# A change to a kernel

A Trainium2 kernel in raw Bass. Each change is traced through the code before it is run; then its result is given, and at the end why.

## The inputs

From the reference program:

~~~python
D_MODEL = 1024
BATCH = 1
SEQ = 512
DEPTH = 2
N_MEM = 256
N_MIXERS = 2
N_A = (DEPTH + 1) // 2
N_B = DEPTH // 2
MIX_WIDTH = D_MODEL
MEM_HEADS = 4
MEM_HEAD_DIM = MIX_WIDTH // 4 // MEM_HEADS
MEM_WIDTH = MEM_HEADS * MEM_HEAD_DIM
MIXER_WIDTH = MIX_WIDTH - MEM_WIDTH
GLA_HEADS = 4
GLA_DV = MIXER_WIDTH // GLA_HEADS
GLA_DK = GLA_DV // 2
GLA_HK = GLA_HEADS * GLA_DK
GLA_GATE_RANK = 16
GLA_GATE_TAU = 16.0
GLA_CHUNK = 64
GLA_IN = 2 * GLA_HK + MIXER_WIDTH + GLA_GATE_RANK + MEM_WIDTH + MIX_WIDTH
DIL_GROUPS = ((128, 1), (512, 4), (2048, 16))
DIL_HEADS = 6
DIL_HEAD_DIM = MIXER_WIDTH // DIL_HEADS
DIL_IN = len(DIL_GROUPS) * 3 * MIXER_WIDTH + MEM_WIDTH + MIX_WIDTH
ROPE_THETA = 500000.0
ROPE_DIM = DIL_HEAD_DIM // 4
NORM_EPS = 1e-6
CTX_LEN = 256
GRID_W = 64
HG_WIDTH = D_MODEL // 2
HG_DIM = 128
HG_HEADS = HG_WIDTH // HG_DIM
CHUNK = 64
DA_WIDTH = D_MODEL // 4
DA_HEADS = 4
DA_V = DA_WIDTH // DA_HEADS
DA_QK = DA_V // 2
Q_BLOCK = 128
FT_GROUPS = 4
def setup_inputs(seed=0):
    out = dict(first_inputs(seed))
    for name, value in second_inputs(seed + 1).items():
        if name != "x":
            out[name + "_2"] = value
    return out
def setup_inputs(seed=0):
    import zlib
    import numpy as np
    out = dict(_drawn_inputs(seed))
    spreads = {}
    factors = {'mem_norm_w': 8.0,
     'norm_w': 2.813,
     'b_gate': 2.694,
     'gla_norm_w': 5.505,
     'norm_g_2': 3.02,
     'hg_lb_logits_2': 8.0,
     'hg_onorm_2': 8.0,
     'da_subln_2': 8.0}
    for name, (base, spread) in spreads.items():
        noise = np.random.default_rng([zlib.crc32(name.encode()), seed]).standard_normal(out[name].shape)
        drawn = base * np.exp(spread * noise) if base else spread * noise
        out[name] = __import__('jax').numpy.asarray(drawn.astype(out[name].dtype))
    for name, factor in factors.items():
        out[name] = (out[name] * factor).astype(out[name].dtype)
    return out
~~~

## The kernel

This version passes the check below. Parts that the changes do not touch are left out, as marked.

~~~python
import math
import itertools
from collections import Counter
from contextlib import ExitStack
import numpy as np
import concourse.bass as bass
from concourse import mybir
F32 = mybir.dt.float32
F32R = mybir.dt.float32r
BF16 = mybir.dt.bfloat16
U16 = mybir.dt.uint16
ALU = mybir.AluOpType
# ... lines 13 to 35 left out
def shape_tables():
# ... lines 37 to 77 left out
    for r in (4, 16):
        off = np.where((qq - ss) % r == 0, 0, neg)
        dg = np.where(((qq - ss) % r == 0) & (ss <= qq), 0, neg)
        out.append(np.concatenate([off, off, off, dg], 1))
# ... lines 82 to 89 left out
class Plan:
    def __init__(self):
        self.steps, self.count = [], Counter()
    def add(self, kind, *key):
        self.count[kind] += 1
        self.steps.append((kind, self.count[kind], key))
        return self.count[kind]
# ... lines 97 to 131 left out
def interleave(jobs, width):
    live, jobs = [], list(jobs)
    while live or jobs:
        while jobs and len(live) < width:
            live.append(jobs.pop(0))
# ... lines 137 to 176 left out
def build(nc, A, out, dump=None):
    with ExitStack() as ctx:
# ... lines 179 to 229 left out
        def vec(name, at_=0, n=8):
            return VEC[:, VO[name] + at_:VO[name] + at_ + n]
# ... lines 232 to 245 left out
        P = Plan()
# ... lines 247 to 269 left out
        def proj(out_, pairs, chunk, need, until, copies, free=()):
# ... lines 271 to 274 left out
            p.n = P.count["pj1"]
            if chunk:
                wuntil[chunk.slot] = (("pj", p.n),)
            for eng, *_ in copies:
                count = copies_a if eng == "a" else copies_d
                count[0] += 1
                p.done.append(("pj_" + eng, count[0]))
# ... lines 282 to 322 left out
        def dump_now(name, ap):
            if dump is not None:
                fence()
                P.add("dump", dump(name, ap), ap, P.count["fence"])
# ... lines 327 to 392 left out
        def project_out(BRv, nb, tiles, gain, extra, wout, copy_to, need=None, after=None, taken=()):
# ... lines 394 to 397 left out
            def turned(i):
                points = []
                for a in range(0, nb, 4):
# ... lines 401 to 411 left out
                    points.append(t.done)
# ... lines 413 to 467 left out
        def prepare(H, begin=True):
            K, V, nt, b = H.K, H.V, H.nt, H.b
            for d, (k, lg, rev, order) in enumerate(H.dirs):
# ... lines 471 to 485 left out
                for a in range(0, nt, 4):
# ... lines 487 to 490 left out
                    got.append(("hp_v", m))
# ... lines 492 to 499 left out
            for g0 in range(0, len(H.steps), per):
# ... lines 501 to 504 left out
                for s_, (a, d) in enumerate(some):
# ... lines 506 to 508 left out
                    H.state[d]["last"] = ("hp_u", m)
# ... lines 510 to 515 left out
        def levels_begin(H, at_):
            i = H.outs[at_]
# ... lines 518 to 522 left out
        def levels_weigh(H, at_):
            i = H.outs[at_]
# ... lines 525 to 534 left out
        def levels_reduce(H, i):
            H.am[i] = []
            for d in range(len(H.dirs)):
# ... lines 538 to 545 left out
                H.am[i].append((ja, Am, ("hl_r", n)))
# ... lines 547 to 555 left out
        def recur(H):
            late = None
            for at_, i in enumerate(H.outs):
                levels_multiply(H, i)
                end = (late, *output(H, late)) if late is not None else None
                if at_ + 1 < len(H.outs):
                    levels_begin(H, at_ + 1)
# ... lines 563 to 567 left out
                if at_ + 1 < len(H.outs):
                    levels_weigh(H, at_ + 1)
# ... lines 570 to 576 left out
        n = P.count["fence"]
# ... lines 578 to 581 left out
        for b_ in range(4):
            r.until[b_] = (("norm_m", 2 * P.count["norm2"]),)
# ... lines 584 to 635 left out
        P.add("ld", "dm", DM, A["k_const"][:, CW["dil"][0]:CW["dil"][1]], P.count["fence"], ())
# ... lines 637 to 647 left out
        sall, sall_until = PS[:, 0:3, :], [(("norm_m", 2 * P.count["norm2"]),)]
        lring.until[0] = sall_until[0]
        qk_done, qk_until = {}, [(), ()]
        def head_project(h):
# ... lines 652 to 654 left out
            for s_ in range(3):
                w = load([(128 * gg, 128, wb[:, 2304 * gg + 768 * s_ + 128 * h:2304 * gg + 768 * s_ + 128 * h + 128])
                          for gg in range(3)], 8, 384)
                for i in range(4):
# ... lines 659 to 679 left out
                    def late(sg=sg, jg=jg, n=n, s_=s_, i=i):
# ... lines 681 to 687 left out
                        done.append(tring.until[j][0])
# ... lines 689 to 692 left out
        def head_attend(h):
            QK, V_ = qkT[h % 2], VV[h % 2]
            for i in range(4):
                n0, n1 = (1 if i == 0 else 2), i + 1
                while SB.full() or PTb.full():
                    yield
                a = Att()
                a.ns = [n0, n1, n1]
                a.nk = n0 + 2 * n1
                js, a.p, a.p_until = SB.take()
                jt, a.t, a.t_until = PTb.take()
                a.qk = [(QK[:, 0, 128 * i:128 * i + 128], QK[:, 3, 128 * (i + 1 - n0):128 * (i + 1)]),
                        (QK[:, 1, 128 * i:128 * i + 128], QK[:, 4, 0:128 * n1]),
                        (QK[:, 2, 128 * i:128 * i + 128], QK[:, 5, 0:128 * n1])]
                a.need, a.s_until = qk_done[h], sall_until[0]
                P.add("da_s", a)
                yield
                n = P.add("da_x", a)
                sall_until[0] = (("da_k", 3 * n),)
                yield
                yield
                groups = []
                for lo in range(0, a.nk, 4):
                    hi = min(a.nk, lo + 4)
                    j, tb, until = tring.take()
                    eng = eng_of(lo // 4)
                    turn_counts["t" + eng] += 1
                    m = P.add("da_t", a, n, lo, hi, tb, until, eng)
                    tring.done(j, ("da_c" + eng, turn_counts["t" + eng]))
                    groups.append(tring.until[j][0])
                SB.done(js, ("da_t", m))
                yield
                a.v = []
                for gg in range(3):
                    a.v += [V_[:, i + 1 - a.ns[gg] + j, 128 * gg:128 * gg + 128] for j in range(a.ns[gg])]
                j, ob, until = oring.take()
                m = P.add("da_o", a, n, groups, ob, until, BR2[:, i, 128 * h:128 * h + 128])
                oring.done(j, ("da_f", m))
                PTb.done(jt, ("da_o", m))
            qk_until[h % 2] = (("da_o", m),)
        gates = gate_job(lambda c: wb[:, 7168 + 512 * c:7168 + 512 * c + 512], lring, th)
        interleave([head_project(0)], 1)
        for h in range(6):
            if h < 5:
                together(head_attend(h), head_project(h + 1), 1)
            else:
                for _ in head_attend(h):
                    next(gates, None)
        fence()
        PB2 = Ring(*[SBs[i][:, 256 * j:256 * j + 256] for i in range(2) for j in range(2)])
        PT2 = Ring(*[PTbs[i][:, 256 * j:256 * j + 256] for i in range(2) for j in range(2)])
        interleave([gates] + mem_jobs(1, QM2, BR2, PB2, PT2, banks(0, 1, 2), banks(5, 6), banks(7)), 5)
        fence()
        gated = gates_applied(BR2)
        project_out(BR2, 8, range(4), lambda k: None, None, A["w_out"][1], add_x, gated)
        fence()
        dump_now("x2", X)
        FW = AR[:, 0:1024]
        P.add("ld", "fw", FW, A["final_norm_w"].rearrange("(o n) -> o n", o=1).broadcast_to([128, 1024]), P.count["fence"], ())
        for i in range(4):
            P.add("fnorm", i)
        fence()
        dump_now("x3", X)
        def residual_rows(ar, l, j, gc):
            GV = ar.get(2048).rearrange("p (c n) -> p c n", c=2)
            cl = ar.get(16)
            dg = [ar.get(128) for _ in range(2)]
            for who in range(2):
                P.add("rr_c", cl[:, 8 * who:8 * who + 8], modcol(l, j, who), gc)
                for half in range(2):
                    P.add("rr", GV[:, who, 512 * half:512 * half + 512], cl[:, 8 * who + 4 * half:8 * who + 4 * half + 4], dg, P.count["rr_c"])
            return GV, [("rr_d", (P.count["rr"] + 1) // 2), ("rr_a", P.count["rr"] // 2)]
        def scale_cols(ar, l, j, gc):
            cols = [ar.get(8) for _ in range(2)]
            for who in range(2):
                n = P.add("cols", cols[who], modcol(l, j, who), gc)
            return cols, ("cols", n)
        def add_normed(y, i, GV, need):
            P.add("an", y, xt(i), GV[:, 0 if i < 4 else 1, :], need)
        arp = con("arope").rearrange("p (c i a n) -> p c i a n", c=2, i=4, a=2)
        cs64 = con("cs64")
        RATE, FILL, MODS = ((0.7, 1.15, 1.15, 1), (0.7, 1.15, 1.15, 1)), ((0.4, 0.75), (0, 0.9)), (0.9, 0.6, 0.6, 0.9)
# ... lines 775 to 812 stand in the diff
            w2 = A["w_in_2"][l]
            gc = lambda j: gcol(l, j)
            ar = Arena()
            BR = ar.get(6 * 768).rearrange("p (i n) -> p i n", i=6)
            FTT = ar.get(2 * 768).rearrange("p (f n) -> p f n", f=2)
            base = ar.at
            cols, cneed = scale_cols(ar, l, 1, gc(0))
            th = norms([Norm(xt(i), [HT3], 128 * i, cols[i // 4], modcol(l, 0, i // 4), [cneed, *xneed]) for i in range(6)])
            U = ar.get(6 * 256).rearrange("p (i n) -> p i n", i=6)
            QKT = ar.get(4 * 768).rearrange("p (f n) -> p f n", f=4)
            DV = ar.get(6 * 256).rearrange("p (i n) -> p i n", i=6)
            PAs, PTds = [ar.get(1536) for _ in range(2)], [ar.get(768) for _ in range(2)]
            early_at = ar.at
            SG, RT = Ring(*[ar.get(512) for _ in range(2)]), Ring(*[ar.get(1024) for _ in range(2)])
            PQ = ar.get(2 * 2 * 512).rearrange("p (c f n) -> p c f n", c=2, f=2)
            lring, tring = banks(0, 1, 2, 3), banks(4, 5)
            for b_ in range(4):
                lring.until[b_] = (("norm_m", 2 * P.count["norm2"]),)
            w = load(w2[:, 2560:3072], 8, 512)
            for i in range(6):
                js, sg, sg_until = SG.take()
                p = tok(hk, i, w, 0, 512, lring, th, sg, "a", free=sg_until)
                ready = p.done[0]
                if i < 4:
                    jr, rt, rt_until = RT.take()
                    n = P.add("rope_a", sg, rt, i, ready, rt_until)
                    RT.done(jr, ("rope_a", n))
                    ready = ("rope_a", n)
                j, tb, until = tring.take()
                eng = eng_of(i)
                turn_counts["q" + eng] += 1
                n = P.add("qturn", [sg[:, 128 * f:128 * f + 128] for f in range(4)], tb, until, ready, QKT[:, :, 128 * i:128 * i + 128], eng, ())
                SG.done(js, ("qturn_p", n))
                tring.done(j, ("qturn_" + eng, turn_counts["q" + eng]))
            w = load(w2[:, 3072:3584], 8, 512)
            for i in range(6):
                tok(hk, i, w, 0, 256, lring, th, DV[:, i, :], eng_of(i))
            for i in range(nt):
                tok(hk, i, w, 256, 256, lring, th, U[:, i, :], eng_of(i))
            fence()
            pq_until = ()
            for who, (n, name, tiles0, off) in enumerate(((T, "k_dft", 0, 0), (TC, "k_dftc", 4, 512))):
                if who and not both:
                    continue
                kt = n // 128
                tabs = [load_flat(A[name][:, c * kt * n:(c + 1) * kt * n], kt * n) for c in range(2)]
                ready = []
                for c in range(2):
                    v = k3(tabs[c].view, kt)
                    for f in range(2):
                        j, bk, until = lring.take()
                        p = proj_now(bk[:, 0:n], [(U[:, tiles0 + k, 128 * f:128 * f + 128], v[:, k, :]) for k in range(kt)], tabs[c], [], until,
                                     [(eng_of(f), PQ[:, c, f, 0:n], bk[:, 0:n], None)], pq_until)
                        lring.done(j, *p.done)
                        ready += p.done
                for f in range(2):
                    j, bk, until = tring.take()
                    p = proj_now(bk[:, 0:n], [(cs64[:, 128 * c:128 * c + 128], PQ[:, c, f, 0:n]) for c in range(2)], None, ready, until,
                                 [(eng_of(f), FTT[:, f, off:off + n], bk[:, 0:n], None)])
                    tring.done(j, *p.done)
                pq_until = (("pj", p.n),)
            fence()
            n = P.count["fence"]
            P.add("ld", "spill", XSP[:, 0:4096], X, n, ())
            spilled[0] += 16
            if both:
                P.add("ld", "spill", XSP[:, 4096:6144], XC, n, ())
                spilled[0] += 16
            ends, ar.at = ar.size, base
            sets = []
            for b_ in range(2):
                def get(n, b_=b_):
                    if b_:
                        return X[:, 768 * n:768 * n + 768] if n < 5 else XC[:, 768 * (n - 5):768 * (n - 4)]
                    return EX[:, 768 * n:768 * n + 768] if n < 5 else ar.get(768)
                t6 = [get(n) for n in range(7)]
                sets.append((t6[0], t6[1:3], t6[3:5], t6[5].rearrange("p (i n) -> p i n", i=6), t6[6].rearrange("p (i n) -> p i n", i=6)))
            set_until = [(), (("spill", spilled[0]),)]
            early, beside = Arena(at=early_at), Arena(at=ar.at, size=early_at)
            def late(cols):
# ... lines 893 to 900 left out
            for h in range(4):
# ... lines 902 to 906 left out
                heads.append(H)
            def project(h, prep=iter(()), prr=prr, slot=None, w2=w2, both=both, l=l, sets=sets, heads=heads, th=th, set_until=set_until):
# ... lines 909 to 935 left out
                n = P.count["hg"]
# ... lines 937 to 940 left out
                H.need += [("hl", P.count["hl"]), ("hg_k", n), ("hq", nq)] + ([] if both else [("qzero", P.count["qzero"])])
# ... lines 942 to 952 left out
                H.gneed = ("hv", P.count["hv"])
                yield from prep
            def main(h, heads=heads, set_until=set_until):
                yield from recur(heads[h])
                set_until[h % 2] = (("hoe", P.count["hoe"]), ("ho", P.count["ho"]), ("hl_p", P.count["hl2"]), ("hl_q", P.count["hl2"]))
            filling = itertools.chain(project(0), prepare(heads[0], False), project(1))
            due = [0]
            def fill(i, filling=filling, due=due, l=l):
                due[0] += FILL[l][i < 4]
                while due[0] >= 1:
                    due[0] -= 1
                    next(filling, None)
            attention_stage(l, [4, 5, 0, 1, 2, 3] if both else [0, 1, 2, 3], QKT, DV, BR, PAs, PTds, SQ, fill)
# ... lines 966 to 978 left out
            n = P.count["fence"]
# ... lines 980 to 1076 left out
            at_ = 2
            for kind, b, c in sched:
                if kind != "act" and at_ < len(work):
                    convert(*work[at_])
                    at_ += 1
# ... lines 1082 to 1108 left out
        P.add("store", P.count["fence"])
        def pe_program(e):
# ... lines 1111 to 1195 left out
            def ho(n, H, i, bk, until):
# ... lines 1197 to 1200 left out
                for d in range(len(H.dirs)):
                    if i in H.state[d]["at"]:
                        e.wait_ge(*H.state[d]["at"][i])
                        e.wait_ge(*H.q_ready[d][1])
                        pairs.append((H.q_ready[d][0][0:H.K, 128 * i:128 * i + 128], H.state[d]["sp"][:, i, :]))
# ... lines 1206 to 1230 left out
            def df_s(n, a):
# ... lines 1232 to 1236 left out
                m.then_inc(sem("df_s"))
            def df_t(n, a):
                e.wait_ge("df_w", n)
# ... lines 1240 to 1243 left out
                m.then_inc(sem("df_t"))
# ... lines 1245 to 1268 left out
            return dict(setup=setup, fence=fence, norm2=norm2, pj0=pj0, pj1=pj1, ma_s=ma_s, ma_t=ma_t, ma_o=ma_o, turn=turn_, mod_m=mod_m, mod_t=mod_t,
                        gl=gl, hp3=hp3, hp4=hp4, hl3=hl3, ho=ho, qturn=qturn, da_s=da_s, da_t=da_t, da_o=da_o, rr=rr, df_s=df_s,
                        df_t=df_t, df_o=df_o, up=up, dn=dn, dump=dumped(e))
        def act_program(e):
            def rstd(st, n, count, name, v):
                e.wait_ge(name, v)
                e.activation(st[:, n:2 * n], st[:, 0:n], ACT.Ln, scale=1.0 / count, bias=eps).then_inc(sem(name))
# ... lines 1276 to 1391 left out
            def df_x(n, a):
                st = stat(36, 8, n)
                e.wait_ge("df_t", n - 2)
# ... lines 1395 to 1399 left out
            def df_t(n, a):
                e.wait_ge("df_t", n)
# ... lines 1402 to 1437 left out
            return dict(setup=setup, fence=fence, norm1=norm1, norm2=norm2, pj1=pj1, ma_x=ma_x, ga=ga, turn=turn_, gl=gl, hp1=hp1, hp3=hp3,
                        hl1=hl1, ho=ho, qturn=qturn, da_x=da_x, da_t=da_t, fnorm=fnorm, rr=rr, an=an, df_x=df_x, df_t=df_t, df_q=df_q,
                        hg=hg, hq=hq, hl=hl, hv=hv, cv=cv, gt=gt, gt_end=gt_end, dump=dumped(e))
        def dve_program(e):
# ... lines 1442 to 1715 left out
            def df_x(n, a):
                st = stat(36, 8, n)
                e.wait_ge("df_s", n)
# ... lines 1719 to 1723 left out
            def df_w(n, a):
# ... lines 1725 to 1731 left out
                stt(p0, p0, st[:, 4:5], p1, ALU.mult, ALU.subtract).then_inc(sem("df_w"))
# ... lines 1733 to 1741 left out
            def df_f(n, a):
# ... lines 1743 to 1775 left out
            return dict(setup=setup, fence=fence, norm1=norm1, norm2=norm2, pj1=pj1, ma_x=ma_x, ma_t=ma_t, ma_f=ma_f, ga=ga, turn=turn_, mod_0=mod_0, mod_h=mod_h, mod_d=mod_d,
                        gl=gl, hp1=hp1, hp2=hp2, hp5=hp5, hl1=hl1, hl2=hl2, hl4=hl4, hoe=hoe, rope_d=rope_d, rope_a=rope_a, qturn=qturn,
                        da_x=da_x, da_t=da_t, da_o=da_o, fnorm=fnorm, rr_c=rr_c, rr=rr, cols=cols, an=an, df_x=df_x, df_w=df_w, df_o=df_o, df_q=df_q,
                        df_f=df_f, qzero=qzero, hg=hg, cv=cv, gt=gt, gt_end=gt_end, dn=dn, dump=dumped(e))
# ... lines 1780 to 1796 left out
        def sp_program(e):
# ... lines 1798 to 1814 left out
            def store(n, fences):
# ... lines 1816 to 1818 left out
                e.wait_ge("dump", 16 * P.count["dump"])
# ... lines 1820 to 1872 left out
~~~

## The check

Each version is built for the chip and then run in the instruction-level simulator with its race detector on. The run must end, and the outputs must be finite and agree with the reference within bounds. A version can fail by a data race, a semaphore race, a deadlock, NaN or inf, wrong values, a read of memory that it has not written, or a refusal by the build. The simulator fills memory that was never written with NaN and refuses most reads of bytes that still belong to an earlier tile.

## Change 1, to the kernel above

~~~diff
--- before.py
+++ after.py
@@ -775,38 +775,40 @@
         xneed = [("xc", 16)]
         spilled = [0]
         def attention_stage(l, tiles, QKT, DV, BR, PAs, PTds, SQ, fill):
-            def finish(a):
-                P.add("df_t", a)
-                fill(a.i)
+            def product(a):
                 P.add("df_o", a)
                 if a.h == 3:
                     P.add("df_q", a, SQ)
-            last, ended = None, None
+            jobs = []
             for i in tiles:
                 for h in range(4):
                     a = Att()
                     a.i, a.h, a.l = i, h, l
                     a.spans, a.k0, a.nk = ([(0, 512), (512, 768)], 0, 6) if i < 4 else ([(512, 768)], 4, 2)
-                    n = P.count["df_s"]
+                    n = len(jobs)
                     a.p, a.t = PAs[n % 2], PTds[n % 2]
                     f, o = h // 2, (h % 2) * 64
                     a.q = [QKT[o + 32 * m:o + 32 * m + 32, f, 128 * i:128 * i + 128] for m in range(2)]
                     a.k = [QKT[o + 32 * m:o + 32 * m + 32, 2 + f, :] for m in range(2)]
                     a.v = [DV[:, a.k0 + j, 64 * h:64 * h + 64] for j in range(a.nk)]
                     a.o, a.rows = BR[:, i, 512 + 64 * h:576 + 64 * h], BR[:, i, 512:768]
-                    P.add("df_s", a)
-                    P.add("df_x", a)
-                    fill(i)
-                    P.add("df_w", a)
-                    if last:
-                        finish(last)
-                    fill(i)
-                    if ended:
-                        P.add("df_f", ended)
-                    ended = last if last and last.h == 3 else None
-                    last = a
-            finish(last)
-            P.add("df_f", last)
+                    jobs.append(a)
+            for at_ in range(len(jobs) + 2):
+                if at_ < len(jobs):
+                    P.add("df_s", jobs[at_])
+                    P.add("df_x", jobs[at_])
+                fill(jobs[min(at_, len(jobs) - 1)].i)
+                if at_ >= 2:
+                    product(jobs[at_ - 2])
+                    fill(jobs[at_ - 2].i)
+                if 1 <= at_ <= len(jobs):
+                    P.add("df_t", jobs[at_ - 1])
+                if at_ < len(jobs):
+                    P.add("df_w", jobs[at_])
+                if at_ >= 3 and jobs[at_ - 3].h == 3:
+                    P.add("df_f", jobs[at_ - 3])
+                fill(jobs[min(at_, len(jobs) - 1)].i)
+            P.add("df_f", jobs[-1])
         for l in range(2):
             both = l == 0
             nt = 6 if both else 4
~~~

### Trace

Step 1. Hunk inventory, in diff order.
- `finish(a)` becomes `product(a)`. It keeps `df_o` and `df_q`, and loses `df_t` and a `fill`.
- `last, ended` becomes the list `jobs`.
- `n = P.count["df_s"]` becomes `n = len(jobs)`. This selects `PAs[n % 2]` and `PTds[n % 2]`.
- The adds move from the tile loop into `for at_ in range(len(jobs) + 2)`. The order there is `df_s, df_x, fill, product(at-2), fill, df_t(at-1), df_w(at), df_f(at-3), fill`.
- The tail is `df_f(jobs[-1])`.
- Touched, among others: PAs, PTds, the `stat(36, 8, n)` columns, the PSUM banks of `df_s`/`df_t`/`df_o`, SQ, BR columns 512:768, and semaphores `df_s`, `df_t`, `df_w`. No new buffer or operand appears.

Step 2. Buffer parity. Layer 0 has 6 tiles times 4 heads = 24 jobs. Layer 1 has 4 times 4 = 16. At layer 1 the old index starts from `P.count["df_s"]` = 24 and the new one from 0. Both are even, so each job gets the slot it had. Handler counts run from 1, so job k has count k+1 in each of `df_s`, `df_x`, `df_t`, `df_w` and `df_o`, and layer 1 starts at 25 for each of them.

Step 3. Does each kind run once per job, in job order? Take layer 0.
- at=0: df_s0, df_x0, df_w0.
- at=1: df_s1, df_x1, df_t0, df_w1.
- at=2: df_s2, df_x2, df_o0, df_t1, df_w2.
- at=12: df_s12, df_x12, df_o10, df_t11, df_w12.
- at=23: df_s23, df_x23, df_o21, df_t22, df_w23.
- at=24: df_o22, df_t23.
- at=25: df_o23, df_q23.

`1 <= at_ <= len(jobs)` gives df_t for 0..23, and `at_ >= 2` gives df_o for 0..23. df_f falls at at=6 (job 3), 10, 14, 18 and 22 (job 19). Job 23 would need at=26, outside the range, so the tail adds it exactly once. df_q falls at at=5, 9, ..., 25, each before its df_f. Counts for all handlers remain aligned.

Step 4. P buffers. ACT df_x has `e.wait_ge("df_t", n - 2)`, and PE df_t ends `m.then_inc(sem("df_t"))`. For job 2 (n=3) the target is 1, met by df_t0, which was added at at=1, ahead of at=2. For job 12 the target is df_t10, added at at=11. The exponentials therefore overwrite PAs[0] only after the transposes have read it, and the awaited transpose never stands behind the waiter. In the other direction, PE df_t has `e.wait_ge("df_w", n)`. df_t11 at at=12 needs df_w11, added at at=11. That is satisfied by earlier work too.

Step 5. PTds reuse. ACT df_t(n) writes a.t after `e.wait_ge("df_t", n)`. Must df_o(n-2) have finished reading the same slot? PE order used to be df_t(n-1), df_o(n-1), df_s(n+1), df_t(n). It is now df_s(n+1), df_o(n-1), df_t(n). In both, df_o(n-1), and with it df_o(n-2), stands ahead of df_t(n) on PE. The Trainium skill's TensorE page says matmuls start and complete in program order, so the `df_t` increment covers those reads. Example: job 2 writes PTds[0] after df_t2 at at=3, while df_o0 ran at at=2. `df_o0` is added one trip before `df_t2`, and that is what keeps this.

Step 6. The transpose bank. PE df_t(n) overwrites what ACT df_t(n-1) copied out. df_o(n-1) consumes that copy in a.t, so it must follow it, and df_o(n-1) still precedes df_t(n). Had df_t come before product, this precedence would have been lost. It does not. Any further wait in lines 1240 to 1243 is left out.

Step 7. The product bank. What does PE know of DVE's evacuation when it reaches df_o(n)? It has passed df_t(n), thus df_w(n). On DVE the old order put df_o(n-2) ahead of df_w(n). The new trip at=n has df_o(n-2) and then df_w(n), the same guarantee. df_o(n-1) was behind df_w(n) before and is behind it still, at trip n+1. So no ordering carried by `df_w` toward this evacuation is lost. The PE df_o lines are left out.

Step 8. Could the longer lag form a cycle? At at=12:
- PE: s12, o10, t11.
- ACT: x12, q10 if any, t11.
- DVE: x12, o10, w12.

o10 needs ACT's copy of t10 from at=11. DVE o10 needs PE o10, which stands only behind s12. s12 needs the score banks drained by x11, which is earlier. ACT t11 needs PE t11, behind o10. Every printed wait points back in the added order, so no cycle appears.

Step 9. Statistic columns. DVE df_x, ACT df_x and df_w use the statistic slot for n (`st = stat(36, 8, n)`). If `stat` has two slots, job n+2 shares the slot of job n. Formerly DVE df_o(n) came before DVE df_x(n+2). Now df_x2 comes before df_o0. If DVE df_o reads a column that df_x writes (maxima or sums), it would get job 2's value or meet ACT's write unordered. If it reads a column that df_w writes, such as the region of `st[:, 4:5]`, df_o0 at least comes before df_w2 on DVE. The body of `stat` and of DVE df_o (within 1733 to 1741) is left out. The printed lines show only df_w using `st[:, 4:5]` as its factor, with no later reader. This remains an open exposure, not a demonstrated fault.

Step 10. Norm stage. For job 3, df_q is at at=5 and df_f at at=6. The next df_q, job 7, is at at=9. SQ and row statistics therefore have one user at a time, as before. BR rows of tile i are complete at df_o of h=3, immediately ahead of df_q. The last df_f precedes whatever follows the stage.

Step 11. Fill calls. Layer 0 went from 3 per job = 72 to 26*2 + 24 = 76. `min(at_, len(jobs) - 1)` keeps the index at 23 at most. `next(filling, None)` tolerates exhaustion. The generator order is unchanged, and its steps carry their own `until` and `need` points. Moving them relative to the attention steps alters timing only, as far as the printed lines go. PAs and PTds lie below `early_at`, away from the `early` arena.

Step 12. Weighing. The buffer rotations all keep their ordering edge, and no wait points forward. The riskiest access is ACT's df_t write into PTds[n % 2] against df_o(n-2). It is closed by df_o(n-2) standing ahead of df_t(n) on PE together with `e.wait_ge("df_t", n)`. What remains is the unseen statistic use of Step 9, which would show as a race or wrong values. The forecast is that the version passes.

Verdict before the run: it passes the check (chance of passing: 69 in 100).

### Result

The version passed the check. It also gave the right result on a Trainium2 chip.

## Why change 1 passed

A near version failed with a data race:

~~~text
RaceCondition: Single-core race (core 0)
READ(AR_61) without proper synchronization with prior op WRITE(AR_61) which is DVE instruction #1218, but this READ is only synchronized with DVE instructions through #1211.
[cut]
~~~

From that version to this one:

~~~diff
--- before.py
+++ after.py
@@ -786,5 +786,5 @@
                     a.i, a.h, a.l = i, h, l
                     a.spans, a.k0, a.nk = ([(0, 512), (512, 768)], 0, 6) if i < 4 else ([(512, 768)], 4, 2)
-                    n = P.count["df_s"]
+                    n = len(jobs)
                     a.p, a.t = PAs[n % 2], PTds[n % 2]
                     f, o = h // 2, (h % 2) * 64
~~~

The easiest place to break is the slot index, now computed where no step is added. `n = len(jobs)` grows with every job, so `a.p, a.t = PAs[n % 2], PTds[n % 2]` alternates. ACT's `e.wait_ge("df_t", n - 2)` allows exactly that distance: job 2 may refill `PAs[0]` after the first transpose.

The near version takes `n = P.count["df_s"]` inside the building loop, while `P.add("df_s", jobs[at_])` comes later. The count stays at 0 throughout layer 0 and at 24 throughout layer 1, so every job gets slot 0. PE's `df_t` for job 0 waits only for `df_w` to reach 1, yet DVE's `df_w` for job 1 writes the same bytes. The message fits: a read of AR_61 synchronized through DVE #1211, with a prior write by #1218. It names neither handler, so that pair is likely, not proved. In the old loop the same expression was safe because `P.add("df_s", a)` ran each trip.

For the transposed buffers, PE order keeps `df_o(n-2)` before `df_t(n)`, and ACT waits on the latter before writing. The skill's TensorE page gives matmuls completing in program order. The deciding rule, that slot distance must match the waited count, comes from the code, with the message agreeing.

The trace in hindsight. Steps 2 and 4 decided it: alternating slots from `len(jobs)`, matched to the `n - 2` wait. Recounted: 24 and 16 jobs, fills 72 to 76, `df_f` for job 19 at trip 22, job 23 in the tail. Step 2 checked the new index but did not ask what the old expression would do in its new place.

Step 6 rests on unprinted bank choices, Step 7 on unprinted PE `df_o` lines, Step 9 on the unprinted `stat` and DVE `df_o`, and Step 11's "alters timing only" on unprinted generator bodies. The pass settles those doubts for the simulator's check; the right result on the chip shows no harm in that run only.

To carry over. When jobs are built in one loop and issued in a later one, check that each alternating-buffer index still advances per job, and compare its reuse distance with the count each reader and writer waits for.
